# A change to a kernel

A Trainium2 kernel in Tile for eight cores. Each change is traced through the code before it is run; then its result is given, and at the end why.

## The inputs

From the reference program:

~~~python
D_MODEL = 1024
BATCH = 1
SEQ = 256
DEPTH = 1
DEC_BATCH = 1
DEC_SEQ = 1024
PAST_LEN = 512
GRID_W = 64
D_CONV = 512
CONV_WIDTH = 31
N_HEADS_NA = 8
HEAD_DIM = 64
D_ATTN = N_HEADS_NA * HEAD_DIM
NA_ROWS_MAX = 8
NA_COLS = 16
N_EXPERTS = 16
D_EXPERT = 2048
EC_CAPACITY = 2
N_MOD = 6
EPS = 1e-6
D_IN = 2 * D_CONV + 3 * D_ATTN + 2 * D_MODEL
kernel_name = "hybrid_conformer_natten_ec_diffusion_step"
_drawn_inputs = setup_float32
def setup_float32(seed: int = 0) -> dict:
    key = jax.random.key(0)
    ks = jax.random.split(key, 24)
    def nrm(k, shape, scale):
        return jax.random.normal(k, shape, jnp.float32) * scale
    L = DEPTH
    return {
        'x_prompt': nrm(ks[0], (BATCH, SEQ, D_MODEL), 1.0),
        'x_sample': nrm(ks[1], (DEC_BATCH, DEC_SEQ, D_MODEL), 1.0),
        'cache_ctx_k': nrm(ks[2], (DEC_BATCH, L, PAST_LEN, N_HEADS_NA, HEAD_DIM), 1.0),
        'cache_ctx_v': nrm(ks[3], (DEC_BATCH, L, PAST_LEN, N_HEADS_NA, HEAD_DIM), 1.0),
        'c': nrm(ks[4], (DEC_BATCH, D_MODEL), 1.0),
        'c_ctx': nrm(ks[5], (D_MODEL,), 1.0),
        'w_ada': nrm(ks[6], (L, D_MODEL, N_MOD * D_MODEL), 0.5 * D_MODEL ** -0.5),
        'b_ada': nrm(ks[7], (L, N_MOD * D_MODEL), 0.02),
        'norm1_g': 1.0 + nrm(ks[8], (L, D_MODEL), 0.02),
        'w_in': nrm(ks[9], (L, D_MODEL, D_IN), D_MODEL ** -0.5),
        'conv_dw_w': nrm(ks[10], (L, CONV_WIDTH, D_CONV), CONV_WIDTH ** -0.5),
        'conv_dw_b': nrm(ks[11], (L, D_CONV), 0.02),
        'conv_ln_g': 1.0 + nrm(ks[12], (L, D_CONV), 0.02),
        'conv_ln_b': nrm(ks[13], (L, D_CONV), 0.02),
        'w_conv_pw': nrm(ks[14], (L, D_CONV, D_MODEL), D_CONV ** -0.5),
        'na_rpb': nrm(ks[15], (L, N_HEADS_NA, 2 * NA_ROWS_MAX - 1, 2 * NA_COLS - 1), 0.1),
        'w_attn_o': nrm(ks[16], (L, D_ATTN, D_MODEL), D_ATTN ** -0.5),
        'w_out': nrm(ks[17], (L, D_MODEL, D_MODEL), D_MODEL ** -0.5),
        'norm2_g': 1.0 + nrm(ks[18], (L, D_MODEL), 0.02),
        'w_router': nrm(ks[19], (L, D_MODEL, N_EXPERTS), D_MODEL ** -0.5),
        'w_gate_e': nrm(ks[20], (L, N_EXPERTS, D_MODEL, D_EXPERT), D_MODEL ** -0.5),
        'w_up_e': nrm(ks[21], (L, N_EXPERTS, D_MODEL, D_EXPERT), D_MODEL ** -0.5),
        'w_down_e': nrm(ks[22], (L, N_EXPERTS, D_EXPERT, D_MODEL), D_EXPERT ** -0.5),
        'final_g': 1.0 + nrm(ks[23], (D_MODEL,), 0.02),
    }
def setup_float32(seed=0):
    import zlib
    import numpy as np
    out = dict(_drawn_inputs(seed))
    spreads = {}
    factors = {'cache_ctx_k': 6.553,
     'cache_ctx_v': 5.582,
     'norm1_g': 3.104,
     'conv_dw_b': 8.0,
     'conv_ln_g': 8.0,
     'conv_ln_b': 8.0,
     'na_rpb': 174.183,
     'norm2_g': 7.209,
     'final_g': 23.729}
    for name, (base, spread) in spreads.items():
        noise = np.random.default_rng([zlib.crc32(name.encode()), seed]).standard_normal(out[name].shape)
        drawn = base * np.exp(spread * noise) if base else spread * noise
        out[name] = __import__('jax').numpy.asarray(drawn.astype(out[name].dtype))
    for name, factor in factors.items():
        out[name] = (out[name] * factor).astype(out[name].dtype)
    return out
def setup_inputs():
    return {k: jnp.asarray(v).astype(jnp.bfloat16) for k, v in setup_float32(0).items()}
~~~

## The kernel

This version passes the check below. Parts that the changes do not touch are left out, as marked.

~~~python
import contextlib
import numpy as np
import concourse.bass as bass
import concourse.tile as tile
from concourse import mybir
from concourse.kernels.custom_comms.mesh import tile_mesh_allgather_device, tile_mesh_alltoall_device
F32 = mybir.dt.float32
BF = mybir.dt.bfloat16
HF = mybir.dt.float16
AF = mybir.ActivationFunctionType
ALU = mybir.AluOpType
AX = mybir.AxisListType
ALL = ("core_a", "core_b", "hbm")
GROUPS = [list(range(8))]
NEG = -1e30
EPS = 1e-6
def input_shard_spec():
    return {
        "cache_ctx_k": (None, None, None, ALL, None),
        "cache_ctx_v": (None, None, None, ALL, None),
        "w_ada": (None, None, ALL),
        "b_ada": (None, ALL),
        "conv_dw_w": (None, None, ALL),
        "conv_dw_b": (None, ALL),
        "na_rpb": (None, ALL, None, None),
        "w_gate_e": (None, ALL, None, None),
        "w_up_e": (None, ALL, None, None),
        "w_down_e": (None, ALL, None, None),
    }
def _constants():
    c = np.zeros((128, 736), np.float32)
    p = np.arange(128)
    c[:, 0:128] = np.eye(128)
    c[:, 128:256] = (p[:, None] < p[None, :])
    qc = p % 64
    cs = np.clip(qc - 8, 0, 48)
    kc = np.arange(64)
    ok = (kc[None, :] >= cs[:, None]) & (kc[None, :] < cs[:, None] + 16)
    c[:, 256:320] = np.where(ok, 0.0, NEG)
    for d in range(31):
        c[d, 320 + 78 - d] = 1.0
        c[d, 320 + 142 - d] = 1.0
    c[:, 520] = p
    c[:, 521] = p % 32
    c[:, 592:600] = 0.0
    c[:, 524:588] = np.concatenate([np.eye(64), np.eye(64)], 0)
    c[:, 600:728] = (p[:, None] % 32) == (p[None, :] % 32)
    return c
def kernel(tc: tile.TileContext, ins: dict, outs: list) -> None:
    nc = tc.nc
    V, S, G, T, Y = nc.vector, nc.scalar, nc.gpsimd, nc.tensor, nc.sync
    y_prompt, y_sample, state_k, state_v = outs
    top = contextlib.ExitStack()
    with top:
        wring = top.enter_context(tc.sbuf_pool(name="wring", bufs=3))
        keep = top.enter_context(tc.sbuf_pool(name="keep", bufs=1))
        pid_y = Y.partition_id()
        ctab = nc.inline_tensor(_constants())
        c32 = keep.tile([128, 736], F32, name="c32")
        Y.dma_start(c32[:, 0:128], ctab[:, 0:128])
        ident32 = c32[:, 0:128]
        iota = c32[:, 520:521]
        iota32 = c32[:, 521:522]
        identb = keep.tile([128, 128], BF, name="identb")
        V.tensor_copy(identb[:], ident32)
        identh = keep.tile([128, 128], HF, name="identh")
        V.tensor_copy(identh[:], ident32)
        trib = keep.tile([128, 128], BF, name="trib")
        onesb = keep.tile([128, 128], BF, name="onesb")
        V.memset(onesb[:], 1.0)
        onesh = keep.tile([128, 128], HF, name="onesh")
        V.memset(onesh[:], 1.0)
        iorow = keep.tile([128, 128], BF, name="iorow")
        G.iota(iorow[:], pattern=[[1, 128]], base=0, channel_multiplier=0, allow_small_or_imprecise_dtypes=True)
        epsc = keep.tile([128, 1], F32, name="epsc")
        V.memset(epsc[:], EPS)
        warm = keep.tile([128, 1], F32, name="warm")
        S.activation(warm[:], epsc[:], AF.Sqrt)
        def rsqrt(out, in_):
            n = out.shape[0]
            S.activation(out, in_, AF.Sqrt, bias=epsc[0:n])
            V.reciprocal(out, out)
        pb = contextlib.ExitStack()
        sB = pb.enter_context(tc.sbuf_pool(name="sB", bufs=1))
        sX = pb.enter_context(tc.sbuf_pool(name="sX", bufs=1, reuse_waits="tile"))
        pa = contextlib.ExitStack()
        sA = pa.enter_context(tc.sbuf_pool(name="sA", bufs=1))
        wada = sA.tile([128, 8, 768], BF, name="wada")
        Y.dma_start(wada[:, 0:2, :], ins["w_ada"][0, 0:256, :].rearrange("(k p) f -> p k f", p=128))
        VV = sB.tile([128, 1344], HF, name="VV")
        V.memset(VV[:], 0.0)
        rowsC = sA.tile([30, 128], BF, name="rowsC")
        S.dma_start(rowsC[0:8, :], ins["c"][0, :].rearrange("(a b) -> a b", a=8))
        S.dma_start(rowsC[8:16, :], ins["c_ctx"][:].rearrange("(a b) -> a b", a=8))
        S.dma_start(rowsC[16:24, :], ins["norm1_g"][0, :].rearrange("(a b) -> a b", a=8))
        S.dma_start(rowsC[24:30, :], ins["b_ada"][0, :].rearrange("(a b) -> a b", a=6))
        rpbr = sA.tile([15, 31], BF, name="rpbr")
        rowsW = sA.tile([32, 128], BF, name="rowsW")
        V.memset(rowsW[:], 0.0)
        xo_s = keep.tile([128, 1024], BF, name="xo_s")
        xo_p = sA.tile([32, 1024], BF, name="xo_p")
        xq_p = keep.tile([128, 256], BF, name="xq_p")
# ... lines 103 to 107 left out
        kc = sA.tile([128, 4, 64], BF, name="kc")
        vc = sB.tile([128, 4, 64], BF, name="vc")
        rowsL = sA.tile([16, 64], BF, name="rowsL")
# ... lines 111 to 115 left out
        wloc = sA.tile([128, 8, 320], BF, name="wloc")
        Y.dma_start(c32[:, 256:600], ctab[:, 256:600])
        bases = [1024, 1536, 0, 512, 2048]
        def load_wloc(js):
            for j in js:
                Y.dma_start(wloc[:, :, 64 * j:64 * j + 64],
                            ins["w_in"][0, :, bass.ds(pid_y * 64 + bases[j], 64)].rearrange("(k p) f -> p k f", p=128))
        load_wloc((2, 3, 0, 1))
        wr = keep.tile([128, 8, 16], BF, name="wrt")
        def loads_after(ap, name):
            t = keep.tile([ap.shape[0], 16], ap.dtype, name=name)
            d = Y.dma_start(t[:], ap)
            return tc.issue_after(d.ins)
        wg = [wring.tile([128, 8, 1024], BF, name="wr") for _ in range(2)]
        wo = [None, None]
        cb = sB.tile([128, 2, 16], F32, name="cb")
        psA = contextlib.ExitStack()
        pA = psA.enter_context(tc.psum_pool(name="pA", bufs=2))
        work = pa.enter_context(tc.sbuf_pool(name="work", bufs=2))
        ss = sA.tile([128, 2], F32, name="ss")
        V.memset(ss[:], 1.0)
        rstd = sA.tile([128, 2], F32, name="rstd")
        hTo = [sB.tile([128, 4, 160], HF, name=f"hTo{h}") for h in range(2)]
        hTg = [sB.tile([128, 4, 160], HF, name=f"hTg{h}") for h in range(2)]
        hT = [sA.tile([128, 8, 4, 160], HF, name=f"hT{h}") for h in range(2)]
        for i, x_ap, n in ((0, xo_s[:], 128), (1, xo_p[:], 32)):
            junk = work.tile([128, 1024], BF, name="junk", bufs=1)
# ... lines 143 to 145 left out
        for i, x_ap, n in ((0, xo_s[:], 128), (1, xo_p[:], 32)):
            xn = work.tile([128, 1024], HF, name="xn")
            V.tensor_scalar_mul(xn[0:n, :], x_ap, rstd[0:n, i:i + 1])
            pt = pA.tile([128, 8, n], HF, name=f"tr{i}", bufs=1)
# ... lines 150 to 156 left out
        ps = pA.tile([128, 30], BF, name="sm")
        T.transpose(ps[:], rowsC[:], identb[0:30, 0:30])
        cT = sA.tile([128, 30], F32, name="cT")
        V.tensor_copy(cT[:], ps[:])
        th = sA.tile([128, 16], F32, name="cth")
        with tc.issue_after(sq_.ins):
            S.activation(th[:], cT[:, 0:16], AF.Tanh, scale=0.5)
        scT = sA.tile([128, 2, 8], HF, name="scT")
        G.tensor_scalar(th[:], th[:], 0.5, 0.5, ALU.mult, ALU.add)
        G.tensor_tensor(scT[:].rearrange("p a b -> p (a b)"), th[:], cT[:, 0:16], ALU.mult)
        pm = pA.tile([128, 2, 6, 2], F32, name="mm", bufs=4)
        with tc.issue_after(lt.ins):
            for r_, ks in enumerate((range(0, 6), range(6, 8))):
                for m in range(6):
                    for k in ks:
                        T.matmul(pm[:, r_, m, :], wada[:, k, 128 * m:128 * m + 128], scT[:, :, k], start=(k == ks[0]), stop=(k == ks[-1]))
        mrow = sA.tile([128, 2, 6], F32, name="mrow")
# ... lines 174 to 176 left out
        modA = sB.tile([128, 8, 12], F32, name="modA")
        ps = pA.tile([128, 32], BF, name="sm")
        T.transpose(ps[:], rowsW[:], identb[0:32, 0:32])
        dwT = sB.tile([128, 32], F32, name="dwT")
        V.tensor_copy(dwT[:], ps[:])
        dwh = sA.tile([128, 32], HF, name="dwh")
        V.tensor_scalar_mul(dwh[:], ps[:], 0.5)
        dg = sB.tile([128, 16, 64], HF, name="dg")
        id2 = sA.tile([128, 64], HF, name="id2")
        V.tensor_copy(id2[:], c32[:, 524:588])
        ps = pA.tile([31, 15], BF, name="sm")
        T.transpose(ps[:], rpbr[:], identb[0:15, 0:15])
        rpbT = sA.tile([31, 16], BF, name="rpbT")
        V.memset(rpbT[:], 0.0)
        V.tensor_copy(rpbT[:, 0:15], ps[:])
        zb = sA.tile([31, 192], BF, name="zb")
        V.tensor_copy(zb[:], c32[0:31, 320:512])
        with tc.collective(replica_groups=GROUPS, shared_outs=[modA[:], hT[0][:], hT[1][:]], sems=3) as cc:
            inc = [cc.remote_dma_broadcast_einops(modA[:], mrow[:].rearrange("p c m -> p (c m)"), remote_sem=cc.sems[0], repeat="R p f -> S p R f")]
            inc += [cc.remote_dma_broadcast_einops(hT[h][:], hTo[h][:], remote_sem=cc.sems[1 + h], repeat="R p k f -> S p R k f") for h in range(2)]
            cc.wait_inc(cc.sems[0], inc[0], acquire=[modA[:]])
            for h in range(2):
                cc.wait_inc(cc.sems[1 + h], inc[1 + h], acquire=[hT[h][:]])
        BT = sB.tile([128, 15, 64], BF, name="BT")
        for hf in range(2):
            pbt = pA.tile([128, 32, 16], F32, name="sm")
# ... lines 203 to 208 left out
        with tc.issue_after(bl.ins):
            pw = pA.tile([128, 512], F32, name="sm")
            for k in range(5):
                wm_ = T.matmul(pw[:], identh[:], VV[:, 0:512], start=True, stop=True)
        dgi = V.tensor_tensor(dg[:], id2[:].unsqueeze(1).to_broadcast([128, 16, 64]),
                              dwh[:].rearrange("p (a b) -> p a b", b=2)[:, :, 0:1].to_broadcast([128, 16, 64]), ALU.mult)
        modT = sB.tile([128, 48, 2], F32, name="modT")
        a1 = sA.tile([128, 8, 2], F32, name="a1")
        mA = modA[:].rearrange("p r (c m) -> p r m c", c=2)
        with tc.issue_after(mr.ins), tc.issue_after(dgi.ins):
            V.tensor_copy(modT[:, 0:18, :].rearrange("p (r m) c -> p r m c", m=6), mA[:, 0:3])
        V.scalar_tensor_tensor(a1[:], modT[:, 8:16, :], 1.0, cT[:, 16:24].unsqueeze(2).to_broadcast([128, 8, 2]), ALU.add, ALU.mult)
        shh = sA.tile([128, 8, 2], HF, name="shh")
        V.tensor_copy(shh[:], modT[:, 0:8, :])
        wc = [sA.tile([128, 8, 320], HF, name=f"wc{cnd}") for cnd in range(2)]
        def weights(lo, hi):
            for cnd in range(2):
                for k in range(8):
                    wl = V.tensor_scalar_mul(wc[cnd][:, k, lo:hi], wloc[:, k, lo:hi], a1[:, k, cnd:cnd + 1])
            return wl
        wl = weights(0, 256)
        with tc.issue_after(wl.ins):
            V.tensor_copy(modT[:, 18:48, :].rearrange("p (r m) c -> p r m c", m=6), mA[:, 3:8])
        pbt = pA.tile([128, 2, 2], F32, name="sm")
        for u, o in enumerate((0, 128)):
            for k in range(8):
                T.matmul(pbt[:, u, :], wloc[:, k, o:o + 128], shh[:, k, :], start=(k == 0), stop=(k == 7))
        bT = sA.tile([128, 2, 2], F32, name="bT")
        S.copy(bT[:], pbt[:])
        bTh = sA.tile([128, 2], F32, name="bTh")
        S.mul(bTh[:], pbt[:, 1, :], 0.5)
        with loads_after(hT[1][0:1, 0, 0, 0:16], "lga"):
            load_wloc((4,))
            Y.dma_start(wr[:], ins["w_router"][0].rearrange("(k p) f -> p k f", p=128))
# ... lines 243 to 252 left out
        qk = sB.tile([128, 1280], HF, name="qk")
        qT = sB.tile([128, 1280], HF, name="qT")
        voff = [15, 527, 1069]
        def proj(pv, c, o, ks):
            for k in ks:
                t = hT[k // 4]
                if c < 2:
                    rhs, ov = t[:, 4 * c:4 * c + 4, k % 4, 0:128], pv[:, 0:512].rearrange("p (r t) -> p r t", r=4)
                else:
                    rhs, ov = t[:, :, k % 4, 128:160], pv[:, 0:256].rearrange("p (r t) -> p r t", r=8)
                mm = T.matmul(ov, wc[c // 2][:, k, o:o + 128], rhs, start=(k == 0), stop=(k == 7))
            return mm
        def vchunk(c, pv):
            n = 512 if c < 2 else 256
            tg = work.tile([64, 512], HF, name="tg")
            S.activation(tg[:, 0:n], pv[64:128, 0:n], AF.Tanh, scale=0.5, bias=bTh[64:128, c // 2:c // 2 + 1])
            V.tensor_scalar_add(tg[:, 0:n], tg[:, 0:n], 1.0)
            vs = V.scalar_tensor_tensor(VV[0:64, voff[c]:voff[c] + n], pv[0:64, 0:n], bT[0:64, 1, c // 2:c // 2 + 1], tg[:, 0:n], ALU.add, ALU.mult)
            G.tensor_copy(VV[64:128, voff[c] - 1:voff[c] - 1 + n], VV[0:64, voff[c]:voff[c] + n])
            return vs
        def qchunk(c, pq):
            n = 512 if c < 2 else 256
            V.tensor_scalar(qk[0:64, 512 * c:512 * c + n], pq[0:64, 0:n], bT[0:64, 0, c // 2:c // 2 + 1], 0.125, ALU.add, ALU.mult)
            S.activation(qk[64:128, 512 * c:512 * c + n], pq[64:128, 0:n], AF.Identity, bias=bT[64:128, 0, c // 2:c // 2 + 1])
            G.tensor_copy(qT[64:128, 512 * c:512 * c + n], qk[0:64, 512 * c:512 * c + n])
        ve = sB.tile([128, 8, 64], HF, name="ve")
        vo = sB.tile([128, 7, 64], HF, name="vo")
        kvp = sB.tile([128, 2, 128], BF, name="kvp")
        vph = sB.tile([128, 2, 64], HF, name="vph")
        xcv = sB.tile([64, 8, 160], HF, name="xcv")
        rcc = sB.tile([64, 8, 160], HF, name="rcc")
        def conv():
            pc = pA.tile([128, 512], F32, name="mm", bufs=4)
# ... lines 286 to 293 left out
            pc = pA.tile([128, 128], F32, name="mm", bufs=4)
# ... lines 295 to 301 left out
        mms = [pA.tile([128, 512], F32, name="mm", bufs=4) for _ in range(4)]
        for c in range(3):
            proj(mms[c], c, 128, lohi[0])
        pj = proj(mms[3], 0, 0, lohi[0])
        with tc.issue_after(pj.ins):
            for c in range(3):
                pj = proj(mms[c], c, 128, lohi[1])
                vs = vchunk(c, mms[c])
            proj(mms[3], 0, 0, lohi[1])
        with tc.issue_after(vs.ins):
            qchunk(0, mms[3])
        with tc.issue_after(pj.ins):
            hTp = sA.tile([128, 8, 256], HF, name="hTp")
            for h in range(2):
                G.tensor_copy(hTp[:, 4 * h:4 * h + 4, :].rearrange("p k (r t) -> p k r t", r=8), hT[h][:, :, :, 128:160].rearrange("p r k t -> p k r t"))
            pq = pA.tile([128, 512], F32, name="mm", bufs=4)
            pj = proj(pq, 1, 0, range(8))
            qchunk(1, pq)
        with tc.issue_after(vs.ins):
            weights(256, 320)
        brep = []
        for cnd in range(2):
            shr = work.tile([128, 8, 128], HF, name="shr")
            S.copy(shr[:], modT[:, 0:8, cnd:cnd + 1].to_broadcast([128, 8, 128]))
            pbr = pA.tile([128, 128], F32, name="sm")
            for k in range(8):
                T.matmul(pbr[:], shr[:, k, :], wloc[:, k, :].rearrange("p (a b) -> p a b", b=64)[:, 1:5:3, :], start=(k == 0), stop=(k == 7))
            br = sA.tile([128, 128], F32, name=f"brep{cnd}")
            S.copy(br[:], pbr[:])
            brep.append(br)
        pvt = pA.tile([128, 8, 64], F32, name="mm", bufs=4)
        for i in range(8):
# ... lines 334 to 338 left out
        pq = pA.tile([128, 512], F32, name="mm", bufs=4)
        proj(pq, 2, 0, range(8))
        qchunk(2, pq)
        pvp = pA.tile([128, 2, 128], F32, name="mm", bufs=4)
# ... lines 343 to 347 left out
        for cnd in range(2):
            shr = work.tile([128, 8, 128], HF, name="shr")
            G.tensor_copy(shr[:], modT[:, 24:32, cnd:cnd + 1].to_broadcast([128, 8, 128]))
            pcb = pA.tile([128, 16], F32, name="sm")
# ... lines 352 to 354 left out
        for k in range(8):
            for cnd, sl_ in ((0, slice(0, 128)), (1, slice(128, 160))):
                G.tensor_scalar(hTg[k // 4][:, k % 4, sl_], hTo[k // 4][:, k % 4, sl_], a1[:, k, cnd:cnd + 1], modT[:, k, cnd:cnd + 1], ALU.mult, ALU.add)
        V.tensor_copy(trib[:], c32[:, 128:256])
        ps = pA.tile([64, 512], BF, name="sm")
        for j in range(4):
            T.transpose(ps[:, 128 * j:128 * j + 128], kc[:, j, :], identb[:])
        kcT = sB.tile([64, 512], BF, name="kcT")
        S.copy(kcT[:], ps[:])
        ps = pA.tile([64, 16], BF, name="sm")
        T.transpose(ps[:], rowsL[:], identb[0:16, 0:16])
        lnT = keep.tile([64, 16], F32, name="lnT")
        V.tensor_scalar_mul(lnT[:], ps[:], 0.5)
        selb = keep.tile([2, 2, 128], BF, name="selb")
        V.tensor_copy(selb[:], c32[0:2, 0:2].unsqueeze(2).to_broadcast([2, 2, 128]))
        pmr = pA.tile([96, 128], F32, name="sm")
        T.transpose(pmr[:], modT[:].rearrange("p f c -> p (f c)"), ident32)
        modh = sA.tile([96, 128], HF, name="modh")
        S.copy(modh[:], pmr[:])
        sDR = top.enter_context(tc.tile_pool(name="sDR", bufs=1, space=bass.MemoryType.DRAM))
        mrows = sDR.tile([96, 128], HF, name="mrows")
        Y.dma_start(mrows[:], modh[:])
        mflat = mrows[:].rearrange("(a c) f -> c a f", c=2)
        with tc.issue_after(pj.ins):
            conv()
        tile_mesh_alltoall_device(tc, rcc[:], xcv[:], "R p S f -> S p R f", replica_groups=GROUPS)
        psA.close()
        pa.close()
        sC = pb.enter_context(tc.sbuf_pool(name="sC", bufs=1))
        EW = {}
        worder = [(nm, e, h) for e in range(2) for nm, h in (("w_gate_e", 0), ("w_up_e", 0), ("w_gate_e", 1), ("w_up_e", 1), ("w_down_e", 0), ("w_down_e", 1))]
        def load_expert(idx, pool):
            nm, e, h = worder[idx]
            t = pool.tile([128, 8, 1024], BF, name="wr")
            if nm == "w_down_e":
                src = ins[nm][0, e, 1024 * h:1024 * (h + 1), :]
            else:
                src = ins[nm][0, e, :, 1024 * h:1024 * (h + 1)]
            Y.dma_start(t[:], src.rearrange("(k p) f -> p k f", p=128))
            EW[nm, e, h] = t
        psB = contextlib.ExitStack()
# ... lines 396 to 400 left out
        xat = sB.tile([128, 8, 160], HF, name="xat")
        def attend(i):
            sm = i < 8
            q0 = 128 * i
            Sx = pS.tile([128, 1024], F32, name="S")
            st = []
            if sm:
                nk = 1024
                for a in range(2):
                    r = 2 * i + a
                    st.append(min(max(r - 4, 0), 8))
                for a in range(2):
                    lo, hi = 64 * a, 64 * a + 64
# ... lines 414 to 422 left out
            nm = wk.tile([128, 1], F32, name="nm")
            V.tensor_reduce(nm[:], Sx[:, 0:nk], AX.X, ALU.max, negate=True)
            p = wk.tile([128, 1024], HF, name="p")
            sm_ = wk.tile([128, 1], F32, name="sum")
            S.activation(p[:, 0:nk], Sx[:, 0:nk], AF.Exp, bias=nm[:], accum_out=sm_[:])
            rs = wk.tile([128, 1], F32, name="rs")
            V.reciprocal(rs[:], sm_[:])
            nb = nk // 128
            pt = pT.tile([128, 8, 128], HF, name="pt")
            for j in range(nb):
                T.transpose(pt[:, j, :], p[:, 128 * j:128 * j + 128], identh[:])
            pts = wk.tile([128, 8, 128], HF, name="pts")
            V.tensor_copy(pts[:, 0:nb], pt[:, 0:nb])
            po = pO.tile([128, 64], F32, name="po")
# ... lines 437 to 440 left out
                def vt(s, j):
                    return ve[:, s // 2 + j, :] if s % 2 == 0 else vo[:, s // 2 + j, :]
# ... lines 443 to 451 left out
            on = wk.tile([128, 64], HF, name="on")
            S.activation(on[:], po[:], AF.Copy, scale=rs[:])
            ot = pO.tile([128, 128], HF, name="po")
# ... lines 455 to 460 left out
        gat = sC.tile([128, 16, 160], HF, name="gat")
        def gates(fp):
            pg = pX.tile([128, 2, 160], F32, name="px")
            for u in range(2):
                f = 2 * fp + u
                for k in range(8):
                    T.matmul(pg[:, u, :], wg[f // 8][:, k, 128 * (f % 8):128 * (f % 8) + 128], hTg[k // 4][:, k % 4, :], start=(k == 0), stop=(k == 7))
            ga = gat[:, 2 * fp:2 * fp + 2, :]
            S.activation(ga, pg[:], AF.Tanh, scale=0.5)
            G.tensor_scalar(ga, ga, 0.5, 0.5, ALU.mult, ALU.add)
        rca = sC.tile([128, 8, 160], HF, name="rca")
        attend(0)
# ... lines 473 to 477 left out
        with loads_after(rcc[:, 0, 0:16], "lgb"):
            wm = [sX.tile([128, 4, 1024], BF, name=f"wm{u}", tag=f"wx{u}") for u in range(2)]
            wo = [sX.tile([128, 4, 1024], BF, name=f"wo{u}") for u in range(2)]
# ... lines 481 to 485 left out
            n2g = sC.tile([128, 1024], BF, name="n2g")
            Y.dma_start(n2g[:], ins["norm2_g"][0:1, :].to_broadcast([128, 1024]))
            fgb = keep.tile([128, 1024], BF, name="fgb")
            Y.dma_start(fgb[:], ins["final_g"][:].unsqueeze(0).to_broadcast([128, 1024]))
            n2gp = sC.tile([128, 256], BF, name="n2gp")
            fgp = keep.tile([128, 256], BF, name="fgp")
# ... lines 492 to 495 left out
            for m, nm in enumerate(("g1", "sh2", "sc2", "g2")):
                pool = keep if nm == "g2" else sC
                for cnd, w in ((0, 1024), (1, 256)):
                    t = pool.tile([128, w], HF, name=f"{nm}{cnd}")
# ... lines 500 to 507 left out
        for cnd, gn in ((0, n2g), (1, n2gp)):
            t = bc["sc2", cnd]
            G.tensor_tensor(t[:], t[:], gn[:], ALU.mult)
            G.tensor_tensor(t[:], t[:], gn[:], ALU.add)
        pmean = pX.tile([64, 160], F32, name="px")
        for r in range(8):
            T.matmul(pmean[:], onesh[0:64, 0:64], rcc[:, r, :], start=(r == 0), stop=(r == 7))
        mean = sC.tile([64, 160], F32, name="mean")
        S.mul(mean[:], pmean[:], 1.0 / 512)
        xc = sC.tile([64, 8, 160], F32, name="xc")
        G.tensor_tensor(xc[:], rcc[:], mean[:].unsqueeze(1).to_broadcast([64, 8, 160]), ALU.subtract)
        sq = sC.tile([64, 8, 160], HF, name="sq", tag="sq")
# ... lines 520 to 524 left out
        pvar = pX.tile([64, 160], F32, name="px")
        for r in range(8):
            T.matmul(pvar[:], onesh[0:64, 0:64], sq[:, r, :], start=(r == 0), stop=(r == 7))
        rv = sC.tile([64, 160], F32, name="rv")
        S.activation(rv[:], pvar[:], AF.Sqrt, bias=epsc[0:64], scale=0.5)
        V.reciprocal(rv[:], rv[:])
        G.tensor_tensor(xc[:], xc[:], rv[:].unsqueeze(1).to_broadcast([64, 8, 160]), ALU.mult)
        for r in range(8):
            G.tensor_scalar(xc[:, r, :], xc[:, r, :], lnT[:, r:r + 1], lnT[:, 8 + r:9 + r], ALU.mult, ALU.add)
        attend(5)
        gates(5)
# ... lines 536 to 539 left out
        xl, pl9 = attend(9)
        tile_mesh_alltoall_device(tc, rca[64:128], xat[64:128], "R p S f -> S p R f", replica_groups=GROUPS)
        tz = sC.tile([64, 8, 160], HF, name="tz")
        with tc.issue_after(xl.ins):
            S.activation(tz[:], xc[:], AF.Tanh)
        sl = sC.tile([64, 8, 160], HF, name="sl", tag="sq")
        V.scalar_tensor_tensor(sl[:], tz[:], 1.0, xc[:], ALU.add, ALU.mult)
        with tc.issue_after(pl9.ins):
            gates(7)
        kvall = keep.tile([128, 8, 2, 128], BF, name="kvall")
        tile_mesh_allgather_device(tc, kvall[:], kvp[:], "R p i f -> S p R i f", replica_groups=GROUPS)
        with loads_after(rca[64:128, 0, 0:16], "lg0"):
            load_expert(1, wring)
            load_expert(2, wring)
# ... lines 554 to 556 left out
        mT = sC.tile([128, 8, 160], HF, name="mT")
        fgs = (range(0, 3), range(3, 6), range(6, 8))
        pyq = pC.tile([128, 256], F32, name="pyq")
        py = pC.tile([128, 1024], F32, name="py")
        def out_proj(fs_):
            for f in fs_:
                for j in range(4):
                    T.matmul(pyq[32 * j:32 * j + 32, :], mT[:, f, 128:160], wo[f // 4][:, f % 4, 256 * j:256 * j + 256], start=(f == 0), stop=(f == 7), tile_position=(0, 32 * j), skip_group_check=True)
            for h in range(2):
                for f in fs_:
                    T.matmul(py[:, 512 * h:512 * h + 512], mT[:, f, 0:128], wo[f // 4][:, f % 4, 512 * h:512 * h + 512], start=(f == 0), stop=(f == 7))
        first = None
        blocks = [pC.tile([128, 3, 160], F32, name="pB_", bufs=2)]
        T.matmul(blocks[0][:, 0, :], wm[0][64:128, 0, 0:128], rca[64:128, 0, :], start=True, stop=False)
        fb = T.matmul(blocks[0][:, 0, :], wm[0][64:128, 1, 0:128], rca[64:128, 1, :], start=False, stop=False)
        with tc.issue_after(fb.ins):
            for gi, fs_ in enumerate(fgs):
                g0, gn = fs_[0], len(fs_)
                pA_ = pC.tile([128, 3, 160], F32, name="pA_", bufs=2)
                pB_ = blocks[0] if gi == 0 else pC.tile([128, 3, 160], F32, name="pB_", bufs=2)
# ... lines 577 to 581 left out
                ta = wk.tile([128, 3, 160], F32, name="ta")
                tb = wk.tile([128, 3, 160], F32, name="tb")
                V.tensor_tensor(ta[:, 0:gn], pA_[:, 0:gn], gat[:, g0:g0 + gn, :], ALU.mult)
                V.tensor_tensor(tb[:, 0:gn], pB_[:, 0:gn], gat[:, 8 + g0:8 + g0 + gn, :], ALU.mult)
                V.tensor_tensor(mT[:, g0:g0 + gn, :], ta[:, 0:gn], tb[:, 0:gn], ALU.add)
                if gi > 0:
                    out_proj(fgs[gi - 1])
            out_proj(fgs[2])
        ss2 = sC.tile([128, 4], F32, name="ss2")
        rs2 = sC.tile([128, 2], F32, name="rs2")
        b4 = sC.tile([128, 128], F32, name="b4")
        G.tensor_copy(b4[:], c32[:, 600:728])
        x2, h2, ht, htT, pl = {}, {}, {}, {}, {}
        h2p = keep.tile([32, 1024], HF, name="h2p")
        h2T = sC.tile([128, 8, 160], HF, name="h2T", tag="sq")
        afT = keep.tile([16, 3, 160], BF, name="afT")
        aff = keep.tile([128, 2, 16], F32, name="aff")
        for cnd, w, src in ((1, 256, pyq), (0, 1024, py)):
            xx = keep.tile([128, w], F32, name=f"x2_{cnd}")
            ht[cnd] = wk.tile([128, w], HF, name=f"ht{cnd}", bufs=1)
            jk = wk.tile([128, 1024], BF, name="jk", bufs=1)
            hw = 256 if cnd else 512
            for h in range(w // hw):
                hs_ = slice(hw * h, hw * h + hw)
                V.tensor_tensor(xx[:, hs_], src[:, hs_], bc["g1", cnd][:, hs_], ALU.mult)
                V.tensor_tensor(xx[:, hs_], xx[:, hs_], (xo_s if cnd == 0 else xq_p)[:, hs_], ALU.add)
                V.tensor_tensor(ht[cnd][:, hs_], xx[:, hs_], bc["sc2", cnd][:, hs_], ALU.mult)
                S.activation(jk[:, hs_], xx[:, hs_], AF.Square, scale=1.0 / 32, accum_out=ss2[:, 2 * cnd + h:2 * cnd + h + 1])
                pt = pC.tile([128, 4, 128], HF, name="pA_", bufs=2)
# ... lines 611 to 618 left out
            pl[cnd] = pC.tile([128, 16], F32, name="pB_", bufs=2)
# ... lines 620 to 624 left out
            else:
                pss = pC.tile([128, 1], F32, name="pA_", bufs=2)
                T.matmul(pss[:], b4[:], ss2[:, 2:3], start=True, stop=True)
                rsqrt(rs2[:, 1:2], pss[:])
            lg = wk.tile([128, 16], F32, name="lg")
            V.scalar_tensor_tensor(lg[0:n], pl[cnd][0:n, :], rs2[0:n, cnd:cnd + 1], cb[0:n, cnd, :], ALU.mult, ALU.add)
            nm = wk.tile([128, 1], F32, name="nm")
            V.tensor_reduce(nm[0:n], lg[0:n, :], AX.X, ALU.max, negate=True)
            ex = wk.tile([128, 16], F32, name="ex")
            sm_ = wk.tile([128, 1], F32, name="sum")
            S.activation(ex[0:n], lg[0:n, :], AF.Exp, bias=nm[0:n], accum_out=sm_[0:n])
            rs = wk.tile([128, 1], F32, name="rs")
# ... lines 637 to 639 left out
            a3 = wk.tile([128, 3, 16], BF, name="a3")
# ... lines 641 to 645 left out
            pa3 = pC.tile([16, 3, 128], BF, name="pB_", bufs=2)
# ... lines 647 to 650 left out
        for cnd, w in ((1, 256), (0, 1024)):
            hh = keep.tile([128, w], HF, name=f"h2_{cnd}")
            V.scalar_tensor_tensor(hh[:], ht[cnd][:], rs2[:, cnd:cnd + 1], bc["sh2", cnd][:], ALU.mult, ALU.add)
            h2[cnd] = hh
        for j in range(4):
            G.tensor_copy(h2p[:, 256 * j:256 * j + 256], h2[1][32 * j:32 * j + 32, :])
        psC.close()
        pb.close()
        sD = top.enter_context(tc.sbuf_pool(name="sD", bufs=1, reuse_waits="tile"))
        aR = sD.tile([2, 8, 480], BF, name="aR")
        hs = sD.tile([128, 8, 1024], HF, name="hs", tag="hs")
        hp = sD.tile([128, 2, 1024], HF, name="hp")
        with tc.collective(replica_groups=GROUPS, shared_outs=[aR[:], hs[:], hp[:]], sems=2) as cc:
            i0 = cc.remote_dma_broadcast_einops(aR[:], afT[:].rearrange("p a b -> p (a b)"), remote_sem=cc.sems[0], rearrange="R (S a) c -> S a R c")
            i1 = cc.remote_dma_broadcast_einops(hs[:], h2[0][:], remote_sem=cc.sems[1], repeat="R p f -> S p R f")
            i2 = cc.remote_dma_broadcast_einops(hp[:], h2p[:].rearrange_multi_partition("(p q) f -> p q f", q=2), remote_sem=cc.sems[1], repeat="R p q f -> S (R p) q f")
            cc.wait_inc(cc.sems[0], i0, acquire=[aR[:]])
            cc.wait_inc(cc.sems[1], i1 + i2, acquire=[hs[:], hp[:]])
        sE = top.enter_context(tc.sbuf_pool(name="sE", bufs=1, reuse_waits="tile"))
        wk2 = top.enter_context(tc.sbuf_pool(name="wk2", bufs=2, reuse_waits="tile"))
        wring2 = top.enter_context(tc.sbuf_pool(name="wring2", bufs=3, reuse_waits="tile"))
        with loads_after(aR[:, 0, 0:16], "lg1"):
            for idx in range(3, 12):
                load_expert(idx, wring2 if (idx // 3) % 2 else wring)
# ... lines 675 to 678 left out
        aP = sE.tile([2, 3, 256], BF, name="aP")
        for u in range(3):
            G.tensor_copy(aP[:, u, :].rearrange("p (b r a) -> p r b a", b=2, r=8), aRv[:, :, u, 128:160].rearrange("p r (a b) -> p r b a", b=2))
        at = sE.tile([128, 10, 2], F32, name="at")
        behind = sE.tile([128, 10], F32, name="behind")
        G.iota(behind[:, 0:8], pattern=[[-128, 8]], base=1023, channel_multiplier=-1, allow_small_or_imprecise_dtypes=True)
        G.iota(behind[:, 8:10], pattern=[[-128, 2]], base=255, channel_multiplier=-1, allow_small_or_imprecise_dtypes=True)
        def columns(lo, hi):
            pat = pR.tile([128, 8, 2], F32, name="pr")
            for i in range(lo, hi):
                for u in range(3):
                    l = aRv[:, i, u, 0:128] if i < 8 else aP[:, u, 128 * (i - 8):128 * (i - 8) + 128]
                    T.matmul(pat[:, i - lo, :], l, identb[0:2, 0:2], start=(u == 0), stop=(u == 2))
            V.tensor_copy(at[:, lo:hi, :], pat[:, 0:hi - lo, :])
        def ranks(e):
            Ab = sE.tile([128, 1280], F32, name="Ab")
            CC = [sE.tile([128, 4, 1024], BF, name=f"CC{h}") for h in range(2)]
            C = [CC[j // 4][:, j % 4, :] for j in range(8)]
            CP = [sE.tile([128, 256], BF, name=f"CP{j}") for j in range(2)]
            acc = sE.tile([128, 20], F32, name="acc")
            G.memset(acc[:, 10:20], 0.0)
            def diag(j):
                lo = 128 * j
                V.scalar_tensor_tensor(C[j][:, lo:lo + 128], Ab[:, lo:lo + 128], at[:, j, e:e + 1], trib[:], ALU.is_le, ALU.mult, accum_out=acc[:, j:j + 1])
            def rest(j, lo, hi):
                V.tensor_scalar(C[j][:, lo:hi], Ab[:, lo:hi], at[:, j, e:e + 1], None, ALU.is_le)
            for c in range(3):
                pab = pE.tile([128, 512], F32, name="pab")
# ... lines 707 to 718 left out
                elif c == 1:
# ... lines 720 to 722 left out
                    for j in range(5):
                        jn = wk2.tile([128, 1024], BF, name="jn", bufs=1)
# ... lines 725 to 729 left out
                else:
                    if e == 0:
                        columns(8, 10)
                    for j in range(2):
                        V.scalar_tensor_tensor(CP[j][:, 0:128], Ab[:, 1024 + 128 * j:1152 + 128 * j], at[:, 8 + j, e:e + 1], trib[:], ALU.is_le, ALU.mult, accum_out=acc[:, 8 + j:9 + j])
                    V.tensor_scalar(CP[0][:, 128:256], Ab[:, 1152:1280], at[:, 8, e:e + 1], None, ALU.is_le, ALU.add, accum_out=acc[:, 18:19])
            if e == 0:
                with tc.issue_after(lp.ins):
                    for k in range(17):
                        pw = pE.tile([128, 2, 160], F32, name="pgu")
                        lp = T.matmul(pw[:], onesb[:], xo_s[:, 0:320].rearrange("p (a b) -> p a b", a=2), start=True, stop=True)
            prk = pR.tile([128, 10], F32, name="pr")
            with tc.issue_after(lp.ins):
                for i in range(8):
                    for j in range(i + 1):
# ... lines 745 to 748 left out
            t1 = sE.tile([128, 10], F32, name="t1")
            V.tensor_tensor(t1[:], behind[:], acc[:, 0:10], ALU.subtract)
            V.tensor_tensor(t1[:], t1[:], acc[:, 10:20], ALU.subtract)
            rk = sE.tile([128, 10], F32, name=f"rk{e}")
            V.tensor_tensor(rk[:], prk[:], t1[:], ALU.add)
            OH = sE.tile([128, 8, 128], HF, name=f"OH{e}")
            for i in range(8):
                V.tensor_scalar(OH[:, i, :], iorow[:], rk[:, i:i + 1], None, ALU.is_equal)
            OHn = wk2.tile([128, 2, 32], HF, name="OHn")
# ... lines 758 to 761 left out
        xe = [sE.tile([128, 8, 160], HF, name=f"xe{e}") for e in range(2)]
        def gather(e):
            rk, OH, OHn = rinfo[e]
            for d in range(8):
                pgx = pE.tile([128, 160], F32, name="pab")
                for i in range(8):
                    T.matmul(pgx[:, 0:128], hs[:, i, 128 * d:128 * d + 128], OH[:, i, :], start=(i == 0), stop=(i == 7))
                for q in range(2):
                    T.matmul(pgx[:, 128:160], hp[:, q, 128 * d:128 * d + 128], OHn[:, q, :], start=(q == 0), stop=(q == 1))
                if d % 2 == 0:
                    S.copy(xe[e][:, d, :], pgx[:])
                else:
                    V.tensor_copy(xe[e][:, d, :], pgx[:])
        ye, yp = [], []
        hids = []
        def gate_up(e, fps):
            if len(hids) <= e:
                hids.append(sE.tile([128, 16, 160], BF, name="hid"))
            hid = hids[e]
            for f in fps:
                pgu = pE.tile([128, 2, 160], F32, name="pgu")
                for u, nm in enumerate(("w_gate_e", "w_up_e")):
                    w = EW[nm, e, f // 8]
                    for k in range(8):
                        T.matmul(pgu[:, u, :], w[:, k, 128 * (f % 8):128 * (f % 8) + 128], xe[e][:, k, :], start=(k == 0), stop=(k == 7))
                sg = wk2.tile([128, 160], F32, name="sg")
                S.activation(sg[:], pgu[:, 0, :], AF.Silu)
                V.tensor_tensor(hid[:, f, :], sg[:], pgu[:, 1, :], ALU.mult)
        yall = {}
        yalp = {}
        pf = {}
        def down(e):
            hid = hids[e]
            pyp = pE.tile([128, 256], F32, name="pyp", bufs=1)
            py = pE.tile([128, 1024], F32, name="py", bufs=1)
            yt = []
            for h in range(2):
# ... lines 799 to 801 left out
                t = sE.tile([128, 512], BF, name=f"ye{e}{h}")
                (S.copy if h == 0 else V.tensor_copy)(t[:], py[:, 512 * h:512 * h + 512])
                yt.append(t)
            for f in range(16):
                w = EW["w_down_e", e, f // 8]
                for j in range(4):
                    T.matmul(pyp[32 * j:32 * j + 32, :], hid[:, f, 128:160], w[:, f % 8, 256 * j:256 * j + 256], start=(f == 0), stop=(f == 15), tile_position=(0, 32 * j), skip_group_check=True)
            ytp = sE.tile([128, 256], BF, name=f"yp{e}")
            V.tensor_copy(ytp[:], pyp[:])
            yalp[e] = sE.tile([128, 8, 256], BF, name="yalp0") if e == 0 else sD.tile([128, 8, 256], BF, name="yalp1", tag="hp")
            if e == 0:
                for h in range(2):
                    yall[e, h] = sE.tile([128, 8, 512], BF, name=f"yall{e}{h}", tag=f"CC{h}")[:]
            else:
                ya = sD.tile([128, 2, 8, 512], BF, name="ya1", tag="hs")
                for h in range(2):
                    yall[e, h] = ya[:, h]
            outs_ = [yall[e, 0], yall[e, 1], yalp[e][:]]
            with tc.collective(replica_groups=GROUPS, shared_outs=outs_, sems=3) as cc:
                inc = [cc.remote_dma_broadcast_einops(o, src[:], remote_sem=cc.sems[n], repeat="R p f -> S p R f") for n, (o, src) in enumerate(zip(outs_, yt + [ytp]))]
                for n in range(3):
                    cc.wait_inc(cc.sems[n], inc[n], acquire=[outs_[n]])
        def combine(e, h):
            if e == 0:
                pf[h] = pE.tile([128, 512], F32, name="pab")
            for r in range(8):
                T.matmul(pf[h][:], OHS[r // 4][:, 2 * (r % 4) + e, :], yall[e, h][:, r, :], start=(e == 0 and r == 0), stop=(e == 1 and r == 7))
        def combine_p(e):
            if e == 0:
                pf["p"] = pR.tile([128, 256], F32, name="pr")
            for r in range(8):
                for j in range(4):
                    T.matmul(pf["p"][32 * j:32 * j + 32, :], OHP[32 * j:32 * j + 32, 2 * r + e, :], yalp[e][32 * j:32 * j + 32, r, :], start=(e == 0 and r == 0), stop=(e == 1 and r == 7), tile_position=(32 * j, 32 * j), skip_group_check=True)
        OHS = []
        OHP = sE.tile([128, 16, 32], BF, name="OHP")
        def exchange_ranks():
            rkx = sE.tile([128, 8, 2], F32, name="rkx")
            rkxp = sE.tile([128, 2, 2], F32, name="rkxp")
            for e in range(2):
                G.tensor_copy(rkx[:, :, e], rinfo[e][0][:, 0:8])
                G.tensor_copy(rkxp[:, :, e], rinfo[e][0][:, 8:10])
            rkr = sE.tile([128, 8, 2], F32, name="rkr")
            rkrp = sE.tile([32, 8, 2], F32, name="rkrp")
            with tc.collective(replica_groups=GROUPS, shared_outs=[rkr[:], rkrp[:]], sems=2) as cc:
                i0 = cc.remote_dma_broadcast_einops(rkr[:], rkx[:], remote_sem=cc.sems[0], rearrange="R p S f -> S p R f")
                i1 = cc.remote_dma_broadcast_einops(rkrp[:].rearrange_multi_partition("(p q) r f -> p q r f", q=2), rkxp[:], remote_sem=cc.sems[1], rearrange="R (S p) q f -> S p q R f")
                cc.wait_inc(cc.sems[0], i0, acquire=[rkr[:]])
                cc.wait_inc(cc.sems[1], i1, acquire=[rkrp[:]])
            return rkr, rkrp
        def scatter_mats():
            rkr, rkrp = rkrs
            rv_ = rkr[:].rearrange("p r e -> p (r e)")
            rvp = rkrp[:].rearrange("p r e -> p (r e)")
            for hf in range(2):
                ptw = pR.tile([128, 8, 128], BF, name="pr")
                for i in range(8):
                    x = 8 * hf + i
                    og = wk2.tile([128, 128], BF, name="og")
                    V.tensor_scalar(og[:], iorow[:], rv_[:, x:x + 1], aff[:, 0, x:x + 1], ALU.is_equal, ALU.mult)
                    T.transpose(ptw[:, i, :], og[:], identb[:])
                OHS.append(sE.tile([128, 8, 128], BF, name=f"OHS{hf}", tag=f"OH{hf}"))
                S.copy(OHS[hf][:], ptw[:])
            ptq = pR.tile([128, 16, 32], BF, name="pr")
            for x in range(16):
                og = wk2.tile([128, 128], BF, name="og")
                V.tensor_scalar(og[0:32, :].rearrange("p (j s) -> p j s", j=4), iorow[0:32, 0:32].unsqueeze(1).to_broadcast([32, 4, 32]), rvp[:, x:x + 1], aff[0:32, 1, x:x + 1], ALU.is_equal, ALU.mult)
                T.transpose(ptq[:, x, :], og[0:32, :], identb[0:32, 0:32])
            S.copy(OHP[:], ptq[:])
        gather(0)
        gate_up(0, range(4))
        rinfo.append(ranks(1))
        rkrs = exchange_ranks()
        gate_up(0, range(4, 16))
        gather(1)
        down(0)
        gate_up(1, range(0, 8))
        scatter_mats()
        gate_up(1, range(8, 16))
        combine_p(0)
        combine(0, 0)
        combine(0, 1)
        down(1)
        ss3 = sE.tile([128, 4], F32, name="ss3")
        rs3 = sE.tile([128, 2], F32, name="rs3")
        x3a = sE.tile([128, 1280], F32, name="x3a", tag="Ab")
        x3 = x3a[:, 0:1024]
        x3p = x3a[:, 1024:1280]
        jk = wk2.tile([128, 1024], BF, name="jk2", bufs=1)
        for h in range(2):
            combine(1, h)
            xs = x3[:, 512 * h:512 * h + 512]
            V.tensor_tensor(xs, pf[h][:], bc["g2", 0][:, 512 * h:512 * h + 512], ALU.mult)
            V.tensor_tensor(xs, xs, x2[0][:, 512 * h:512 * h + 512], ALU.add)
            S.activation(jk[:, 512 * h:512 * h + 512], xs, AF.Square, scale=1.0 / 32, accum_out=ss3[:, h:h + 1])
        combine_p(1)
        V.tensor_tensor(ss3[:, 3:4], ss3[:, 0:1], ss3[:, 1:2], ALU.add)
        rsqrt(rs3[:, 0:1], ss3[:, 3:4])
        fin = []
        for h in range(2):
            ff = sE.tile([128, 512], BF, name=f"fin{h}", tag=f"ye0{h}")
            V.scalar_tensor_tensor(ff[:], x3[:, 512 * h:512 * h + 512], rs3[:, 0:1], fgb[:, 512 * h:512 * h + 512], ALU.mult, ALU.mult)
            fin.append(ff)
        V.tensor_tensor(x3p, pf["p"][:], bc["g2", 1][:], ALU.mult)
        V.tensor_tensor(x3p, x3p, x2[1][:], ALU.add)
        S.activation(jk[:, 0:256], x3p, AF.Square, scale=1.0 / 32, accum_out=ss3[:, 2:3])
        pss = pE.tile([128, 1], F32, name="pyp", bufs=1)
        T.matmul(pss[:], c32[:, 600:728], ss3[:, 2:3], start=True, stop=True)
        rsqrt(rs3[:, 1:2], pss[:])
        finp = sE.tile([128, 256], BF, name="finp")
        V.scalar_tensor_tensor(finp[:], x3p, rs3[:, 1:2], fgp[:], ALU.mult, ALU.mult)
        psE.close()
        fs = [sE.tile([128, 8, 512], BF, name=f"fs{h}", tag=f"CC{h}") for h in range(2)]
        fp_ = sE.tile([128, 8, 256], BF, name="fp_", tag="yalp0")
        outs_ = [fs[0], fs[1], fp_]
        with tc.collective(replica_groups=GROUPS, shared_outs=[o[:] for o in outs_], sems=3) as cc:
            inc = [cc.remote_dma_broadcast_einops(o[:], src[:], remote_sem=cc.sems[n], repeat="R p f -> S p R f") for n, (o, src) in enumerate(zip(outs_, [fin[0], fin[1], finp]))]
            for n in range(3):
                cc.wait_inc(cc.sems[n], inc[n], acquire=[outs_[n][:]])
        for i in range(2):
            Y.dma_start(state_k[0, 0, 128 * i:128 * i + 128], kvall[:, :, i, 0:64])
            Y.dma_start(state_v[0, 0, 128 * i:128 * i + 128], kvall[:, :, i, 64:128])
        for h in range(2):
            Y.dma_start(y_sample[0, :, 512 * h:512 * h + 512].rearrange("(r p) d -> p r d", p=128), fs[h][:])
        for j in range(4):
            Y.dma_start(y_prompt[0, :, 256 * j:256 * j + 256].rearrange("(r p) d -> p r d", p=32), fp_[32 * j:32 * j + 32])
~~~

## The check

Each version is built for the chip and then run in the instruction-level simulator with its race detector on. The run must end, and the outputs must be finite and agree with the reference within bounds. A version can fail by a data race, a semaphore race, a deadlock, NaN or inf, wrong values, a read of memory that it has not written, or a refusal by the build. The simulator fills memory that was never written with NaN and refuses most reads of bytes that still belong to an earlier tile. Tile gives a tile its slot at its first write; tiles of one tag take their slots in the order in which the code first writes them, while other ready work may be reordered; a deadlock over slots is found when the kernel is built. The race detector takes semaphore waits and drains, with what follows from them, as order. Queue order serves between TensorE's matmuls and transposes, except in the row-tile case below; on another engine it does not order a compute instruction's write after an earlier compute instruction's read, whatever the distance. It also counts as data races, when nothing orders them, two engines on one PSUM bank and 32-partition quadrant, reads included; two matmuls from different row tiles of one tiling mode into one bank and quadrant; and two Pool instructions in which different Q7 cores both read or both write the same 16 partitions, the cores being counted from each operand's start partition. A wait on an engine's compute instruction covers its earlier compute instructions. Most reads of SBUF or PSUM bytes last written under another tensor's name are refused, padding included.

## Change 1, to the kernel above

~~~diff
--- before.py
+++ after.py
@@ -3,6 +3,8 @@
 import concourse.bass as bass
 import concourse.tile as tile
 from concourse import mybir
+from concourse.libnrt import PhysicalAddress, logical_to_physical_core_id
+from concourse.kernels.custom_comms.operand import get_peer_info
 from concourse.kernels.custom_comms.mesh import tile_mesh_allgather_device, tile_mesh_alltoall_device
 F32 = mybir.dt.float32
 BF = mybir.dt.bfloat16
@@ -896,11 +898,8 @@
         combine_p(1)
         V.tensor_tensor(ss3[:, 3:4], ss3[:, 0:1], ss3[:, 1:2], ALU.add)
         rsqrt(rs3[:, 0:1], ss3[:, 3:4])
-        fin = []
-        for h in range(2):
-            ff = sE.tile([128, 512], BF, name=f"fin{h}", tag=f"ye0{h}")
-            V.scalar_tensor_tensor(ff[:], x3[:, 512 * h:512 * h + 512], rs3[:, 0:1], fgb[:, 512 * h:512 * h + 512], ALU.mult, ALU.mult)
-            fin.append(ff)
+        fin = sE.tile([128, 1024], BF, name="fin")
+        V.scalar_tensor_tensor(fin[:], x3, rs3[:, 0:1], fgb[:], ALU.mult, ALU.mult)
         V.tensor_tensor(x3p, pf["p"][:], bc["g2", 1][:], ALU.mult)
         V.tensor_tensor(x3p, x3p, x2[1][:], ALU.add)
         S.activation(jk[:, 0:256], x3p, AF.Square, scale=1.0 / 32, accum_out=ss3[:, 2:3])
@@ -910,17 +909,26 @@
         finp = sE.tile([128, 256], BF, name="finp")
         V.scalar_tensor_tensor(finp[:], x3p, rs3[:, 1:2], fgp[:], ALU.mult, ALU.mult)
         psE.close()
-        fs = [sE.tile([128, 8, 512], BF, name=f"fs{h}", tag=f"CC{h}") for h in range(2)]
-        fp_ = sE.tile([128, 8, 256], BF, name="fp_", tag="yalp0")
-        outs_ = [fs[0], fs[1], fp_]
-        with tc.collective(replica_groups=GROUPS, shared_outs=[o[:] for o in outs_], sems=3) as cc:
-            inc = [cc.remote_dma_broadcast_einops(o[:], src[:], remote_sem=cc.sems[n], repeat="R p f -> S p R f") for n, (o, src) in enumerate(zip(outs_, [fin[0], fin[1], finp]))]
-            for n in range(3):
-                cc.wait_inc(cc.sems[n], inc[n], acquire=[outs_[n][:]])
         for i in range(2):
             Y.dma_start(state_k[0, 0, 128 * i:128 * i + 128], kvall[:, :, i, 0:64])
             Y.dma_start(state_v[0, 0, 128 * i:128 * i + 128], kvall[:, :, i, 64:128])
-        for h in range(2):
-            Y.dma_start(y_sample[0, :, 512 * h:512 * h + 512].rearrange("(r p) d -> p r d", p=128), fs[h][:])
-        for j in range(4):
-            Y.dma_start(y_prompt[0, :, 256 * j:256 * j + 256].rearrange("(r p) d -> p r d", p=32), fp_[32 * j:32 * j + 32])
+        fs = sD.tile([128, 8, 1024], BF, name="fs", tag="hs")
+        fp_ = sE.tile([128, 8, 256], BF, name="fp_", tag="yalp0")
+        outs_ = [fs, fp_]
+        with tc.collective(replica_groups=GROUPS, shared_outs=[o[:] for o in outs_], sems=2) as cc:
+            for arm in tc.SwitchCoreId([mybir.EngineType.Pool, mybir.EngineType.SP]):
+                me = arm.logical % 8
+                first = logical_to_physical_core_id(arm.logical - me, arm.node_id_4)
+                to = get_peer_info(arm.pa, PhysicalAddress.from_phys(first, node_id=arm.node_id_4))
+                for n, (o, src) in enumerate(zip(outs_, (fin, finp))):
+                    cc.remote_dma(o[:, me, :], src[:], remote_sem=cc.sems[n], pid=to.peer_pid, routing_id=to.peer_routing_id, dma_engine_mask=to.peer_dma_mask)
+                if me == 0:
+                    total = sum(
+                        get_peer_info(PhysicalAddress.from_phys(logical_to_physical_core_id(arm.logical + r, arm.node_id_4), node_id=arm.node_id_4), arm.pa).peer_dma_mask.bit_count()
+                        for r in range(8))
+                    for n in range(2):
+                        cc.wait_inc(cc.sems[n], total, acquire=[outs_[n][:]])
+                    for h in range(2):
+                        Y.dma_start(y_sample[0, :, 512 * h:512 * h + 512].rearrange("(r p) d -> p r d", p=128), fs[:, :, 512 * h:512 * h + 512])
+                    for j in range(4):
+                        Y.dma_start(y_prompt[0, :, 256 * j:256 * j + 256].rearrange("(r p) d -> p r d", p=32), fp_[32 * j:32 * j + 32])
~~~

### Trace

1. The diff, hunk by hunk.
 - Imports: `PhysicalAddress`, `logical_to_physical_core_id`, `get_peer_info`.
 - `fin`: two `[128, 512]` tiles on tags `ye00`, `ye01` become one `[128, 1024]` BF tile on its own tag in `sE`, written by one VectorE instruction over `x3`.
 - Collective: `fs` moves from two tiles on tags `CC0`, `CC1` of `sE` to one `[128, 8, 1024]` tile on tag `hs` of `sD`. `fp_` stays on `yalp0`. Semaphores drop from three to two.
 - The broadcast becomes one `cc.remote_dma` per source, inside `tc.SwitchCoreId` arms on Pool and SP, aimed at the group's first core.
 - `cc.wait_inc` and the `y_sample` and `y_prompt` stores run only in the arm with `me == 0`. The state stores move ahead of the collective.

2. The new `fin`. `x3 = x3a[:, 0:1024]` is `[128, 1024]` F32, `fgb` is `[128, 1024]` BF and `rs3[:, 0:1]` is a `[128, 1]` pointer scalar. All start at partition 0 in SBUF, so the two SBUF inputs share a start quadrant. Both halves of `x3` are written in the `for h in range(2)` loop before `rsqrt(rs3[:, 0:1], ss3[:, 3:4])`. Column 512h+c gets the value that the old `fin[h]` held at c. Writer and shapes are in order.

3. Space: does another 2048 bytes per partition fit? The old tags `ye00`, `ye01`, `CC0`, `CC1` remain for other tiles, so nothing shrinks. Bytes at this phase, small tiles rounded up to 32:
 - `keep`: c32 2944, six 128-column constants 1536, epsc and warm 64, xo_s 2048, xq_p 512, wrt 256, four printed load markers 128, lnT 64, selb 512, fgb and fgp 2560, g2 2560, kvall 4096, afT 960, aff 128, x2 5120, h2p 2048, h2 2560: 28096.
 - `wring` and `wring2`: 3 × 16384 each, 98304.
 - `sD`: 7680 + 16384 + 4096 = 28160.
 - `sE`: aP 1536, at and behind 160, Ab 5120, CC 16384, CP 1024, acc, t1 and rk 288, OH 4096, xe 5120, hid 5120, ye 4096, yp 1024, yalp0 4096, OHP 1024, rank exchange 224, ss3 and rs3 64, finp 512, fin 2048: 51936.
 - `wk2`: jn 2048, OHn 256, sg 1280, og 512, jk2 2048: 6144.
 The sum is 212640. The Trainium skill's SBUF page gives about 208 KiB usable, about 212800. The printed tiles fit with about 200 bytes left. Left-out lines might hold a further small tile; that cannot be counted. The margin stays a risk, not a finding.

4. Slot of `fs`. Tag `hs` has one slot and three tiles in order: `hs`, `ya1`, `fs`. `hs` and `ya1` are `8·1024·2 = 16384` and `2·8·512·2 = 16384` bytes, and `fs` is `8·1024·2 = 16384`. Does `fs` take bytes that are still read? `ya1` is read only by `combine(1, h)` through `yall[1, h]`; both calls stand before the final collective, and `fin` depends on them through `pf[h]` and `x3`. The slot therefore passes without a cycle: nothing that frees `ya1` waits on `fs`.

5. Peers' writes into core 0. Core r might finish early and write `fs[:, r, :]` while core 0 still runs `combine(1, 1)` on `ya1`. The transfers stand inside `tc.collective(replica_groups=GROUPS, shared_outs=[o[:] for o in outs_], sems=2)`, which names both destinations. The language's note on `issue_after` says a collective has ready signals that its peers wait for. `fs` and `fp_` are in `shared_outs`, so the readiness of these slots is covered by that signal. `fp_` likewise follows `yalp[0]`, read by `combine_p(0)`.

6. Destination slices, by hand. Arm me=0 writes `fs[:, 0, :]` and `fp_[:, 0, :]`; me=3 writes index 3; me=7 writes index 7. Source `fin` is `[128, 1024]` against `o[:, me, :]` `[128, 1024]`; `finp` is `[128, 256]` against `[128, 256]`. The eight slices are disjoint and cover the tile. With `first = logical_to_physical_core_id(arm.logical - me, ...)`, every arm of a group of eight aims at the same core, its member 0.

7. Semaphore count. Each sender's mask is `get_peer_info(arm.pa, first).peer_dma_mask`. The receiver sums `get_peer_info(core r, arm.pa).peer_dma_mask.bit_count()` for r from 0 to 7, with `arm.logical + r` where me is 0. Sender and destination stand in the same argument order on both sides, so each r contributes its own mask, including r = 0, the copy to itself. Could the wait be met early? Each `sems[n]` receives only transfer n of each core, so `total` needs all eight to be complete. That a remote transfer adds one per masked engine is consistent with the DMA page, where each participating engine's last descriptor posts +1; the Trainium skill does not state the count for a masked remote transfer.

8. Cores 1 to 7 have no `wait_inc`. Their own semaphores receive nothing, because all transfers go to member 0, so no increment goes unmatched there. Their `fs` and `fp_` are never read either: the only reads stand under `if me == 0`. No NaN from unwritten bytes can be read by this path.

9. Stores in the arm. `wait_inc(cc.sems[n], total, acquire=[outs_[n][:]])` precedes the reads of `fs` and `fp_` by `Y.dma_start`. SP is one of the switch's two engines, so the stores can be placed in the arm. `fs[:, :, 512h:512h+512]` is `[128, 8, 512]`, matching `(r p) d -> p r d` with p=128. `fp_[32j:32j+32]` is `[32, 8, 256]`, matching p=32. Values equal the former ones.

10. Output coverage: only member 0 now stores `y_sample` and `y_prompt`, while all cores store the state. Is that wrong values or unwritten output? Before the change every core stored the same whole tensors, so one core's copy is complete. The printed code does not say which core's copy is compared. Member 0 is the natural holder of an unsharded output; this remains the second open risk.

11. Moved state stores. `kvall` is written by the earlier allgather and lies in `keep`, untouched by the final collective. The DMAs write `state_k` and `state_v` only, disjoint from the y outputs. No removed wait served them.

12. Weighing: no printed line gives a certain fault. The riskiest new access is the peers' write into `fs` over the former `ya1`, closed by `shared_outs=[o[:] for o in outs_]`, with the reads closed by the `total` wait. What remains is the narrow space margin and the single-core outputs. The forecast is a pass, with moderate confidence.

Verdict before the run: it passes the check (chance of passing: 66 in 100).

### Result

The version passed the check.

## Why change 1 passed

A near version read memory that it had not written, or went out of bounds:

~~~text
concourse.bass_interp.WorkerFailure: Worker process crashed during simulation: 2 (exit code 1), 3 (exit code 1), 4 (exit code 1), 5 (exit code 1), 6 (exit code 1), 7 (exit code 1), 8 (exit code 1)
Worker 2 raised RuntimeError: Attempt to read data for sbuf tensor fs_3446 (id: 348) accessed memory that's potentially conflicting with
- ya1_3363 (line 818, id: 341)
(The other workers' errors are in this exception's `raised`, and on stderr.)
~~~

From that version to this one:

~~~diff
--- before.py
+++ after.py
@@ -910,9 +910,12 @@
         V.scalar_tensor_tensor(finp[:], x3p, rs3[:, 1:2], fgp[:], ALU.mult, ALU.mult)
         psE.close()
+        for i in range(2):
+            Y.dma_start(state_k[0, 0, 128 * i:128 * i + 128], kvall[:, :, i, 0:64])
+            Y.dma_start(state_v[0, 0, 128 * i:128 * i + 128], kvall[:, :, i, 64:128])
         fs = sD.tile([128, 8, 1024], BF, name="fs", tag="hs")
         fp_ = sE.tile([128, 8, 256], BF, name="fp_", tag="yalp0")
         outs_ = [fs, fp_]
         with tc.collective(replica_groups=GROUPS, shared_outs=[o[:] for o in outs_], sems=2) as cc:
-            for arm in tc.SwitchCoreId([mybir.EngineType.Pool]):
+            for arm in tc.SwitchCoreId([mybir.EngineType.Pool, mybir.EngineType.SP]):
                 me = arm.logical % 8
                 first = logical_to_physical_core_id(arm.logical - me, arm.node_id_4)
@@ -926,9 +929,6 @@
                     for n in range(2):
                         cc.wait_inc(cc.sems[n], total, acquire=[outs_[n][:]])
-        for i in range(2):
-            Y.dma_start(state_k[0, 0, 128 * i:128 * i + 128], kvall[:, :, i, 0:64])
-            Y.dma_start(state_v[0, 0, 128 * i:128 * i + 128], kvall[:, :, i, 64:128])
-        for h in range(2):
-            Y.dma_start(y_sample[0, :, 512 * h:512 * h + 512].rearrange("(r p) d -> p r d", p=128), fs[:, :, 512 * h:512 * h + 512])
-        for j in range(4):
-            Y.dma_start(y_prompt[0, :, 256 * j:256 * j + 256].rearrange("(r p) d -> p r d", p=32), fp_[32 * j:32 * j + 32])
+                    for h in range(2):
+                        Y.dma_start(y_sample[0, :, 512 * h:512 * h + 512].rearrange("(r p) d -> p r d", p=128), fs[:, :, 512 * h:512 * h + 512])
+                    for j in range(4):
+                        Y.dma_start(y_prompt[0, :, 256 * j:256 * j + 256].rearrange("(r p) d -> p r d", p=32), fp_[32 * j:32 * j + 32])
~~~

The easiest place to break is the read of `fs` on cores other than member 0. Every send goes to `first`, so on members 1 to 7 no remote write ever fills `fs` or `fp_`; their bytes there still belong to `ya1` and `yalp0`.

The line that keeps this right is `if me == 0:`, under which the `y_sample` and `y_prompt` stores now stand, with `mybir.EngineType.SP` added to the switch so that `Y` can issue them in the arm.

In the near version the same stores followed the join, so all eight cores ran them. Its message fits: workers 2 to 8 crashed and worker 1 is not listed, and worker 2's read of `fs` met bytes of `ya1`, the former tile of tag `hs`. The moved state stores do not bear on this.

On member 0 the stores read buffers named in `acquire=[outs_[n][:]]`, so they wait for `total`, the sum of the eight senders' own mask counts. The declared wait itself executes nothing; the later reads carry it. The deciding rule, that most reads of bytes last written under another tensor's name are refused, comes from the check, and the message shows it for this read. What a chip would have stored from members 1 to 7: not run.

The trace in hindsight. The forecast was right. Step 8 decided it: "the only reads stand under `if me == 0`", which is precisely what the near version lacked; step 9 adds the SP engine and the `acquire` order.

Step 8's "Their own semaphores receive nothing" holds for remote increments only: where arms announce different totals on one slot, the join pads the others up to the largest, so members 1 to 7 are brought up to `total` there without any transfer. Step 3's margin is a sum over printed tiles with left-out lines open; the pass settles that the whole fits, not that margin. Step 7's one increment per masked engine was inferred; the run agrees with `total`. Step 10's guess that member 0's copy serves for the outputs is settled by the pass. Step 5 rested on the collective's ready signals for `shared_outs`, and no race was reported.

To carry over. When a broadcast becomes a send to one core, check that every later read of the destination, output stores included, runs only on that core, since the others' slot still holds the earlier tile's bytes.
